# A change to a kernel

A Trainium2 kernel in raw Bass. Each change is traced through the code before it is run; then its result is given, and at the end why.

## The inputs

From the reference program:

~~~python
D_MODEL = 1024
BATCH = 1
SEQ = 1024
DEPTH = 2
N_MIXERS = 2
EXPAND = 2
D_INNER = EXPAND * D_MODEL
POOL_WINDOWS = (2, 4, 8, 16)
N_POOL_GROUPS = len(POOL_WINDOWS)
POOL_GROUP_DIM = D_INNER // N_POOL_GROUPS
SB_HEADS = 16
SB_QK_DIM = 64
SB_V_DIM = D_INNER // SB_HEADS
SB_QK_WIDTH = SB_HEADS * SB_QK_DIM
Q_BLOCK = 128
RMS_EPS = 1e-6
N_POOL_LAYERS = (DEPTH + 1) // 2
N_SB_LAYERS = DEPTH // 2
DEPTH_2 = 1
CHUNK = 64
N_MIXERS_2 = 3
N_LAYERS_A = len(range(0, DEPTH_2, N_MIXERS_2))
N_LAYERS_B = len(range(1, DEPTH_2, N_MIXERS_2))
N_LAYERS_C = len(range(2, DEPTH_2, N_MIXERS_2))
D_FF = 4 * D_MODEL
CONV_W = 4
GDN_DK = 128
GDN_DV = 128
GDN_HEADS = D_MODEL // GDN_DK
GDN_QK = GDN_HEADS * GDN_DK
GDN_V = GDN_HEADS * GDN_DV
GDN_CONV_CH = 2 * GDN_QK + GDN_V
GDN_IN = GDN_CONV_CH + GDN_V + 2 * GDN_HEADS
S5_GROUP = 16
S5_GROUPS = D_MODEL // S5_GROUP
S5_STATE = 64
M2_INNER = 2 * D_MODEL
M2_HEAD_DIM = 64
M2_HEADS = M2_INNER // M2_HEAD_DIM
M2_GROUPS = 8
def setup_inputs(seed=0):
    out = dict(first_inputs(seed))
    for name, value in second_inputs(seed + 1).items():
        if name != "x":
            out[name + "_2"] = value
    return out
def setup_inputs(seed=0):
    import zlib
    import numpy as np
    out = dict(_drawn_inputs(seed))
    spreads = {}
    factors = {'pool_scale': 4.441,
     'norm_mix_g_2': 3.075,
     'norm_mlp_g_2': 11.326,
     'gdn_o_norm_g_2': 17.82,
     'final_norm_g_2': 7.672}
    for name, (base, spread) in spreads.items():
        noise = np.random.default_rng([zlib.crc32(name.encode()), seed]).standard_normal(out[name].shape)
        drawn = base * np.exp(spread * noise) if base else spread * noise
        out[name] = __import__('jax').numpy.asarray(drawn.astype(out[name].dtype))
    for name, factor in factors.items():
        out[name] = (out[name] * factor).astype(out[name].dtype)
    return out
~~~

## The kernel

This version passes the check below. Parts that the changes do not touch are left out, as marked.

~~~python
import concourse.bass as bass
from concourse import mybir
from concourse.alu_op_type import AluOpType as ALU
from contextlib import ExitStack, contextmanager
import numpy as np
F32, F32R = mybir.dt.float32, mybir.dt.float32r
ACT = mybir.ActivationFunctionType
P = 128
S, D, DI = 1024, 1024, 2048
HALF = 512
KC, TT = D // P, S // P
GROUPS, WINDOWS = 4, (2, 4, 8, 16)
PAD = max(WINDOWS)
EPS = 1e-6
class Tally:
    def __init__(self, start=0):
        self.base, self.n, self.turn, self.per = start, 0, None, 0
    def add(self, k=1):
        self.n += k
        return self.value()
    def value(self, ahead=0):
        v = self.base + self.n + ahead
        assert v > 0 or self.turn is None
        return v if self.turn is None else self.turn * self.per + v
    @property
    def fixed(self):
        return self.base + self.n
@contextmanager
def turns(engine, count, per_turn):
    with engine.Fori(0, count) as i:
        for tally, per in per_turn:
            assert tally.turn is None and tally.n == 0 or tally.turn is None
            tally.base, tally.n, tally.turn, tally.per = tally.base + tally.n, 0, i, per
        yield i
        for tally, per in per_turn:
            assert tally.n == per, (tally.n, per)
    for tally, per in per_turn:
        tally.base, tally.n, tally.turn, tally.per = tally.base + per * count, 0, None, 0
# ... lines 39 to 42 left out
def build(nc, t, out):
    ctx = ExitStack()
    with ctx:
        at = [16640]
        def place(name, shape, dt=F32, offset=None):
            size = int(np.prod(shape[1:])) * 4
            if offset is None:
                offset = at[0]
# ... lines 51 to 53 left out
        def sem(name):
            return ctx.enter_context(nc.semaphore(name))
        raw = [place(f"weights_raw_{s}", [P, KC * P]) for s in range(2)]
        w_hi = [place(f"weights_hi_{s}", [P, KC * P], F32R) for s in range(2)]
        w_lo = [place(f"weights_lo_{s}", [P, KC * P], F32R) for s in range(2)]
        inv = place("inv_rms", [P, S])
        gains = place("norm_gains", [P, 6, KC])
        ident = place("identity", [P, P])
        mean_of = place("mean_matrix", [P, P])
        eps_col = place("eps_column", [P, 3])
        A_hi = place("state_a_hi", [P, KC, S], F32R)
        A_lo = place("state_a_lo", [P, KC, S], F32R)
        free0 = at[0]
# ... lines 67 to 95 left out
        y_early = [nc.alloc_sbuf_tensor_at(f"mixed_early_{c}", [P, S], F32, offset=x.manual_sbuf_range[0])
                   for c, x in enumerate([q_stack[0], k_stack_hi[0], k_stack_lo[0], v_hi[0], v_lo[0]])]
        at[0] = free0
        hacc_o = place("stream_again", [P, KC, S])
        B_hi, B_lo = place("state_b_hi", [P, KC, S], F32R), place("state_b_lo", [P, KC, S], F32R)
# ... lines 101 to 109 stand in the diff
        x_sum = nc.alloc_sbuf_tensor_at("x_square_sum", [P, TT], F32, offset=pool_lo.manual_sbuf_range[0] + 3 * D * 4)
        pool_sum, pool_square = pool_hi.manual_sbuf_range[0] + 2 * S * 4, pool_lo.manual_sbuf_range[0] + 2 * S * 4
        pool_sum = nc.alloc_sbuf_tensor_at("pool_square_sum", [P, S], F32, offset=pool_sum)
        pool_square = [nc.alloc_sbuf_tensor_at(f"pool_square_{s}", [P, S], F32, offset=pool_square + s * S * 4) for s in range(2)]
        at[0] = free0
# ... lines 115 to 132 left out
        gT8 = nc.alloc_sbuf_tensor_at("g_T", [8, S], F32, offset=XT.manual_sbuf_range[0])
        GT8 = nc.alloc_sbuf_tensor_at("log_decay_T", [8, TT, P], F32, offset=oT.manual_sbuf_range[0])
        reset = nc.alloc_sbuf_tensor_at("chunk_reset", [8, TT, P], F32, offset=NT.manual_sbuf_range[0])
        sp8 = nc.alloc_sbuf_tensor_at("softplus_T", [8, S], F32, offset=QD.manual_sbuf_range[0])
        at[0] = max(at[0], free0 + 28 * S * 4)
# ... lines 138 to 140 left out
        head_par = place("head_parameters", [8, 4])
        last_row = place("last_row_ones", [P, P])
        g_dram = nc.dram_tensor("log_decay_dram", (HEADS, S), F32).ap()
# ... lines 144 to 149 stand in the diff
        weights_hi, weights_lo = sem("weights_hi_done"), sem("weights_lo_done")
        bank_full, bank_free = sem("bank_full"), sem("bank_free")
        consts_landed, consts_made, dve_step = sem("consts_landed"), sem("consts_made"), sem("dve_step")
# ... lines 153 to 177 left out
        mix_chunk, mix_squared, mix_summed, mix_mean = sem("mix_chunk_final"), sem("mix_squared"), sem("mix_summed"), sem("mix_mean")
# ... lines 179 to 181 left out
        last_chunk, last_squared, last_summed, last_mean = sem("last_chunk_final"), sem("last_squared"), sem("last_summed"), sem("last_mean")
        last_scaled, last_turned, last_copied, last_root = sem("last_gained"), sem("last_turned"), sem("last_copied"), sem("last_root")
        out_by_dve, out_by_act = sem("out_scaled_by_vector"), sem("out_scaled_by_scalar")
        blocks_saved, blocks_back, inverse_saved, x_blocks = sem("blocks_saved"), sem("blocks_back"), sem("inverse_saved"), sem("x_blocks")
        block_step, row_asked = sem("block_step"), sem("row_asked")
        p_pe, p_dve, p_act, p_pool = sem("prep_products"), sem("prep_vector"), sem("prep_scalar"), sem("prep_masked")
        row_landed, silu_in, silu_done, conv_step = sem("row_landed"), sem("silu_in"), sem("silu_done"), sem("conv_step")
# ... lines 189 to 194 stand in the diff
        POOL_PREP = ["dsub", "maskD", "Db", "x0", "xb", "knc"]
        PE_MAIN = (["P4", "T3", "Q4", "turn_v", "P5", "T4", "Q5", "P6", "T5", "Q6", "T6"]
                   + [f"{x}{c}" for c in range(TT) for x in "KUS" if c or x != "K"] + ["osums"])
# ... lines 198 to 200 left out
        EVENTS = {("pe", 0): (d_pe, PE_MAIN), ("dve", 0): (d_dve, DVE_MAIN), ("act", 0): (d_act, ACT_MAIN),
                  ("pe", 1): (p_pe, PE_PREP), ("dve", 1): (p_dve, DVE_PREP), ("act", 1): (p_act, ACT_PREP), ("pool", 1): (p_pool, POOL_PREP)}
        class Events:
            def __init__(self, engine, mine):
                self.engine, self.mine, self.head, self.prep, self.next = engine, mine, 0, 0, [0, 0]
            def at(self, who, name):
                kind = 0 if (who, 0) in EVENTS and name in EVENTS[who, 0][1] else 1
# ... lines 208 to 215 left out
            def did(self, name, ins):
                kind = 0 if (self.mine, 0) in EVENTS and name in EVENTS[self.mine, 0][1] else 1
                s, names = EVENTS[self.mine, kind]
                assert names[self.next[kind] % len(names)] == name, (name, names[self.next[kind] % len(names)])
# ... lines 220 to 226 stand in the diff
        OUT_K, OUT_AT, OUT_HOPS = KC - 1, 6, 25
        def out_triples(hop):
            return [(x // OUT_K, x % OUT_K) for x in range(8 * OUT_K) if OUT_AT + x * OUT_HOPS // (8 * OUT_K) == hop]
# ... lines 230 to 247 left out
        w_up, w_down = rows(t["mlp_w1_2"]), rows(t["mlp_w2_2"])
        block = ctx.enter_context(nc.Block())
        @block.sync
        def _(sp):
            def load_x(j):
                sp.dma_start(x_in[:, 2 * j:2 * j + 2, :], x_nat[:, 2 * j:2 * j + 2, :]).then_inc(x_landed[j], 16)
            def vec(dst, src, landed=consts_landed):
                sp.dma_start(dst, src, allow_slow_non_contiguous=True).then_inc(landed, 16)
            tile = Tally()
            def load(src, k, asked=None):
                slot = tile.fixed % 2
                sp.wait_ge(weights_lo, tile.value(1))
                if asked:
                    sp.sem_inc(asked, 1)
                sp.dma_start(raw[slot][:, :].rearrange("p (k n) -> p k n", k=k), src).then_inc(weights_landed[slot], 16)
                tile.add()
# ... lines 264 to 424 left out
            sp.dma_start(stream_dram, hacc_o[:, :, :]).then_inc(stream_saved, 16)
            ev.prep = 1
            def next_row(e):
                ev.now("dve", "qd")
                sp.sem_inc(row_asked, 1)
# ... lines 430 to 450 left out
            for c in range(4):
                sp.wait_ge(yg_lo, c + 1)
                load_stream(hacc_o, c)
            load_out2(3)
            for c in range(4, KC - 1):
                sp.wait_ge(yg_lo, c + 1)
                load_stream(hacc_o, c)
            load_out2(4)
            load(w_out2[:, KC - 1:KC, :], 1)
            load_out2(5)
            sp.wait_ge(yg_lo, KC)
# ... lines 462 to 472 stand in the diff
                sp.dma_start(out_rows[:, c, :], out_nat[:, c, :]).then_inc(out_stored, 16)
            sp.wait_ge(out_stored, 16 * TT)
        N_CONSTS = 11 + GROUPS * (PAD + 1)
        @block.gpsimd
        def _(pool):
            pool.memset(ident[:, :], 0.0).then_inc(consts_made, 1)
            pool.memset(mean_of[:, :], 1.0 / D).then_inc(consts_made, 1)
# ... lines 480 to 516 left out
            for c in range(TT):
                pool.wait_ge(x_squared, c + 1)
                pool.tensor_tensor(x_diag[:, c, :], ident[:, :], x_sum[:, c:c + 1].to_broadcast([P, P]), ALU.mult).then_inc(x_diagonal, 1)
            sum_squares(pool_chunk, pool_squared, pool_summed, pool_sum, pool_square)
            z_r, sc_r, gt_r, pst = Tally(3), Tally(), Tally(), Tally()
            def mask(n):
# ... lines 523 to 528 left out
                pool.sem_inc(mask_begun, 1)
# ... lines 530 to 547 left out
            def gate(b, h):
                if h == 0:
                    pool.wait_ge(gate_sig_done, gt_r.add())
                hs = slice(h * HALF, h * HALF + HALF)
# ... lines 552 to 649 left out
        def _(pe):
# ... lines 651 to 653 left out
            def gemm(kc, cols, rhs, ready=None):
                slot = tile.fixed % 2
                pe.wait_ge(weights_lo, tile.value(3))
                tile.add()
                for m in range(cols):
                    for h in range(2):
                        bank = half.fixed % 4
                        pe.wait_ge(bank_free, half.value(1))
                        half.add()
                        for k in range(kc):
                            if ready and m == h == 0:
                                ready()
                            at = (k * cols + m) * P
                            hi, lo = rhs(k, slice(h * HALF, h * HALF + HALF))
                            whi, wlo = w_hi[slot][:, at:at + P], w_lo[slot][:, at:at + P]
                            pe.matmul(psum[:, bank, :], whi, hi, start=(k == 0), stop=False)
                            pe.matmul(psum[:, bank, :], whi, lo, start=False, stop=False)
                            last = pe.matmul(psum[:, bank, :], wlo, hi, start=False, stop=(k == kc - 1))
                        last.then_inc(bank_full, 1)
            A = lambda k, c: (A_hi[:, k, c], A_lo[:, k, c])
# ... lines 674 to 683 left out
            def first_part(slot, h, k):
                bank, at = 2 * slot + h, k * P
                hi, lo = A(k, slice(h * HALF, h * HALF + HALF))
                whi, wlo = w_hi[slot][:, at:at + P], w_lo[slot][:, at:at + P]
# ... lines 688 to 933 left out
            def out2_tile(between):
# ... lines 935 to 937 left out
                for first, end in ((0, OUT_K), (OUT_K, KC)):
                    for h in range(2):
                        bank = (half.fixed + h) % 4
                        if first == 0:
                            pe.wait_ge(bank_free, half.value(1 + h))
                        for k in range(first, end):
                            if h == 0 and k == OUT_K:
                                pe.wait_ge(yg_lo, KC)
                            hi, lo = A(k, slice(h * HALF, h * HALF + HALF))
                            whi, wlo = w_hi[slot][:, k * P:k * P + P], w_lo[slot][:, k * P:k * P + P]
# ... lines 948 to 1051 left out
            gemm_part(base[0], 1, 0, KC, A)
            with turns(pe, HEADS - 1, [(tile, 4), (half, 8), (blk, 16 * P // BLK)]) as e:
# ... lines 1054 to 1057 left out
            v_silu[0] = 4 * HEADS - 1
            assert half.fixed % 4 == 2
            head("last")
# ... lines 1061 to 1067 stand in the diff
                kp[0] += 1
            def up(first=False):
                for m in range(KC):
                    gemm(KC, 1, Bs, paced if first and m == 0 else None)
# ... lines 1072 to 1105 stand in the diff
            sdone, nd, npe = Tally(), Tally(), Tally()
            gi, pi, yi = Tally(), Tally(), Tally()
            def split_weights(done):
                slot = tile.fixed % 2
                tile.add()
                act.wait_ge(weights_landed[slot], landed[slot].add(16))
                if done is not None:
                    act.wait_ge(bank_full, done)
                act.activation(w_hi[slot][:, :], raw[slot][:, :], ACT.Copy).then_inc(weights_hi, 1)
            def root(dst, mean, which):
                act.activation(dst, mean, ACT.Ln, bias=eps_col[:, which:which + 1]).then_inc(norm_act, 1)
                act.wait_ge(norm_act, nd.add())
                act.activation(dst, dst, ACT.Exp, scale=-0.5).then_inc(norm_act, 1)
# ... lines 1119 to 1123 left out
            for n in range(2 * KC):
                k, hs = n % KC, slice(n // KC * HALF, n // KC * HALF + HALF)
                act.wait_ge(x_copied, n + 1)
                act.activation(A_hi[:, k, hs], hacc[:, k, hs], ACT.Copy, scale=gains[:, 0, k:k + 1]).then_inc(state_hi, 1)
                if n % 2:
# ... lines 1129 to 1132 left out
                    act.activation(x_square[c % 2][:, :], x_in[:, c, :], ACT.Square, accum_out=x_sum[:, c:c + 1]).then_inc(x_squared, 1)
# ... lines 1134 to 1137 left out
            def group(last, first=False):
                for step in range(14):
# ... lines 1140 to 1147 left out
                    if step < 8 and step % 2 == 0:
                        act.wait_ge(pooled_in, pi.add())
                        act.activation(pool_hi[:, step // 2, :], win[0][:, PAD:], ACT.Copy).then_inc(pooled_hi_done, 1)
# ... lines 1151 to 1153 left out
                    elif step == 8 or step == 9:
                        for c in range(2):
                            act.wait_ge(y_in, yi.add())
                            if step == 9 and c == 0:
                                act.wait_ge(bank_full, halves.value())
                            act.activation((yA_hi, pool_hi)[step - 8][:, c, :], gated[:, 2 * (step - 8) + c, :], ACT.Copy).then_inc(y_hi_done, 1)
# ... lines 1160 to 1250 left out
            for c in range(KC):
# ... lines 1252 to 1255 left out
                for w in range(2):
                    if c >= 2:
                        act.wait_ge(mid_summed, 2 * c - 3 + w)
                    act.activation((squares_o if c else y_stage)[w][:, :], hacc_o[:, c, :], ACT.Square,
                                   scale=gains[:, 2, c:c + 1] if w else 1.0).then_inc(mid_squared, 1)
# ... lines 1261 to 1285 left out
            rl = Tally()
# ... lines 1287 to 1402 left out
            def next_state(i):
                c = CHUNK_ORDER[i]
                act.wait_ge(mix_chunk, i + 1)
                act.activation(B_hi[:, c, :], hacc_o[:, c, :], ACT.Copy, scale=gains[:, 4, c:c + 1]).then_inc(state_hi, 1)
                act.wait_ge(mix_summed, i + 1)
                act.activation(mix_square[:, :], hacc_o[:, c, :], ACT.Square).then_inc(mix_squared, 1)
            split_weights(halves.value())
            halves.add(8)
            for i in range(KC):
                next_state(i)
# ... lines 1413 to 1442 stand in the diff
            act.activation(inv_col[:, :], inv_col[:, :], ACT.Exp, scale=-0.5).then_inc(last_root, 1)
# ... lines 1444 to 1450 stand in the diff
            tile, half = Tally(), Tally()
            sth, npe, nact = Tally(), Tally(), Tally()
            gs, phd, yhd = Tally(), Tally(), Tally()
# ... lines 1454 to 1456 left out
            def split_weights():
                slot = tile.fixed % 2
                dve.wait_ge(weights_hi, tile.add())
                dve.tensor_tensor(w_lo[slot][:, :], raw[slot][:, :], w_hi[slot][:, :].bitcast(F32), ALU.subtract).then_inc(weights_lo, 1)
            def take():
                bank = half.fixed % 4
                dve.wait_ge(bank_full, half.add())
                return psum[:, bank, :]
            dve.sem_inc(weights_lo, 2)
            dve.sem_inc(bank_free, 4)
            dve.sem_inc(logits_taken, 3)
            dve.sem_inc(a_turned, 4)
            dve.sem_inc(a_lo_done, 2)
            dve.sem_inc(values_done, 2)
            dve.sem_inc(o_taken, 1)
            dve.sem_inc(y_saved, 16)
# ... lines 1473 to 1476 left out
            def x_rest(n):
                k, hs = n % KC, slice(n // KC * HALF, n // KC * HALF + HALF)
                dve.wait_ge(state_hi, sth.add())
                dve.scalar_tensor_tensor(out=A_lo[:, k, hs], in0=hacc[:, k, hs], scalar=gains[:, 0, k:k + 1],
                                         in1=A_hi[:, k, hs].bitcast(F32), op0=ALU.mult, op1=ALU.subtract).then_inc(state_lo, 1)
# ... lines 1482 to 1490 left out
            dve.sem_inc(stream_done, 1)
# ... lines 1492 to 1494 left out
            def state_rest(c):
                dve.wait_ge(state_hi, sth.add())
                dve.scalar_tensor_tensor(out=A_lo[:, c, :], in0=hacc[:, c, :], scalar=gains[:, 1, c:c + 1],
                                         in1=A_hi[:, c, :].bitcast(F32), op0=ALU.mult, op1=ALU.subtract).then_inc(state_lo, 1)
# ... lines 1499 to 1580 left out
            def rest_of_weights(n, b):
# ... lines 1582 to 1584 left out
                hi = aT_hi[r][:, 0:w // P, c * P:c * P + P].bitcast(F32)
                dve.tensor_tensor(aT_lo[r][:, 0:w // P, c * P:c * P + P], psum[:, 5 + n % 2, 0:w].rearrange("p (j q) -> p j q", q=P), hi,
                                  ALU.subtract).then_inc(a_lo_done, 1)
            def take2():
                bank = half.fixed % 2
                dve.wait_ge(bank_full, half.add())
                return psum[:, bank, :]
            def stage(h, dst, done):
                src = take2()
                hs = slice(h * HALF, h * HALF + HALF)
# ... lines 1595 to 1609 left out
            def take_gate(b, h, free=True):
# ... lines 1611 to 1613 left out
                hs = slice(h * HALF, h * HALF + HALF)
# ... lines 1615 to 1618 left out
            def take_o(b, h):
                dve.wait_ge(sb_gate_silu, gsl.add())
                hs = slice(h * HALF, h * HALF + HALF)
# ... lines 1622 to 1742 left out
            did("sp", dve.tensor_tensor(sp8[:, :], sp8[:, :], gT8[:, :], ALU.max))
# ... lines 1744 to 1820 left out
            def add_to(hacc, m, h, src):
                dst = hacc[:, m, h * HALF:h * HALF + HALF]
                dve.tensor_tensor(dst, dst, src, ALU.add).then_inc(bank_free, 1)
# ... lines 1824 to 1947 left out
            def take_chunk(i):
# ... lines 1949 to 1951 left out
                dve.wait_ge(bank_free, half.value(4))
                dve.sem_inc(mix_chunk, 1)
            def next_rest(i):
                c = CHUNK_ORDER[i]
                dve.wait_ge(state_hi, sth.add())
                dve.scalar_tensor_tensor(out=B_lo[:, c, :], in0=hacc_o[:, c, :], scalar=gains[:, 4, c:c + 1],
                                         in1=B_hi[:, c, :].bitcast(F32), op0=ALU.mult, op1=ALU.subtract).then_inc(state_lo, 1)
# ... lines 1959 to 1969 left out
            for i in range(5, KC):
                if i < KC - 1:
                    split_weights()
                c = CHUNK_ORDER[i]
# ... lines 1974 to 2018 stand in the diff
        'gdn_w_out_2', 'final_norm_g_2']
_OUTS = [((1, 1024, 1024), 'float32')]
# ... lines 2021 to 2036 left out
~~~

## The check

Each version is built for the chip and then run in the instruction-level simulator with its race detector on. The run must end, and the outputs must be finite and agree with the reference within bounds. A version can fail by a data race, a semaphore race, a deadlock, NaN or inf, wrong values, a read of memory that it has not written, or a refusal by the build. The simulator fills memory that was never written with NaN and refuses most reads of bytes that still belong to an earlier tile. The race detector takes semaphore waits and drains, with what follows from them, as order. Queue order serves between TensorE's matmuls and transposes, except in the row-tile case below; on another engine it does not order a compute instruction's write after an earlier compute instruction's read, whatever the distance. It also counts as data races, when nothing orders them, two engines on one PSUM bank and 32-partition quadrant, reads included; two matmuls from different row tiles of one tiling mode into one bank and quadrant; and two Pool instructions in which different Q7 cores both read or both write the same 16 partitions, the cores being counted from each operand's start partition. A wait on an engine's compute instruction covers its earlier compute instructions. Most reads of SBUF or PSUM bytes last written under another tensor's name are refused, padding included.

## Change 1, to the kernel above

~~~diff
--- before.py
+++ after.py
@@ -101,9 +101,27 @@
         y_stage = [place(f"mixed_staged_{s}", [P, S]) for s in range(2)]
         squares_o = [place(f"squares_o_{s}", [P, S]) for s in range(2)]
         out_nat = nc.alloc_sbuf_tensor_at("out_natural", [P, TT, D], F32, offset=free0 + KC * S * 4)
-        last_gained = [nc.alloc_sbuf_tensor_at(f"last_gained_{s}", [P, S], F32, offset=B_lo.manual_sbuf_range[0] + s * S * 4) for s in range(2)]
-        last_square, last_sum = (nc.alloc_sbuf_tensor_at(n, [P, S], F32, offset=B_lo.manual_sbuf_range[0] + s * S * 4) for n, s in (("last_square", 2), ("last_square_sum", 3)))
-        inv_col = nc.alloc_sbuf_tensor_at("inv_rms_by_token", [P, TT], F32, offset=B_lo.manual_sbuf_range[0] + 4 * S * 4)
+        KB = 1024
+        a0, b0, tail0 = A_hi.manual_sbuf_range[0], free0 + KC * S * 4, free0 + 3 * KC * S * 4
+        BLOCKS = ("b11", "b21", "b22", "t3", "t1", "t2", "t4")
+        PRODUCTS = ("b11", "t2", "t3", "t1", "b21", "t4", "b22")
+        block_home = {"b11": a0, "t4": a0 + 16 * KB, "b22": a0 + 32 * KB, "t2": b0, "t3": b0 + 16 * KB, "t1": b0 + 32 * KB, "b21": b0 + 48 * KB}
+        relu_in_place = {n: nc.alloc_sbuf_tensor_at(f"relu_{n}_landed", [P, 4, 2, HALF], F32, offset=block_home[n]) for n in BLOCKS}
+        relu_blk = {n: nc.alloc_sbuf_tensor_at(f"relu_{n}", [P, 4, 2, HALF], F32R, offset=block_home[n]) for n in BLOCKS}
+        relu_stage = nc.alloc_sbuf_tensor_at("relu_blocks_staged", [P, 7, 2, HALF], F32R, offset=a0 + 16 * KB)
+        relu_stage_f = nc.alloc_sbuf_tensor_at("relu_blocks_staged_f32", [P, 7, 2, HALF], F32, offset=a0 + 16 * KB)
+        r_first = nc.alloc_sbuf_tensor_at("relu_first", [P, S], F32, offset=a0 + 44 * KB)
+        down_hi = [nc.alloc_sbuf_tensor_at(f"down_weights_hi_{s}", [P, HALF], F32R, offset=a0 + (48 + 2 * s) * KB) for s in range(3)]
+        down_lo_w = [nc.alloc_sbuf_tensor_at(f"down_weights_lo_{s}", [P, HALF], F32R, offset=a0 + (54 + 2 * s) * KB) for s in range(3)]
+        WH = [x[:, :] for x in down_hi] + [x[:, c:c + HALF] for x in w_hi for c in (0, HALF)]
+        WL = [x[:, :] for x in down_lo_w] + [x[:, c:c + HALF] for x in w_lo for c in (0, HALF)]
+        row_sum = [nc.alloc_sbuf_tensor_at(f"down_weights_row_sum_{s}", [P, HALF], F32, offset=a0 + (60 + 2 * s) * KB) for s in range(2)]
+        down_raw = [[nc.alloc_sbuf_tensor_at(f"down_weights_raw_{s}", [P, KC * P], F32, offset=tail0 + 4 * s * KB) for s in range(2)], raw]
+        first_product = [nc.alloc_sbuf_tensor_at(f"first_product_{s}", [P, HALF], F32, offset=tail0 + (8 + 4 * s) * KB) for s in range(2)]
+        shared_sum = [nc.alloc_sbuf_tensor_at(f"shared_sum_{s}", [P, HALF], F32, offset=tail0 + (10 + 4 * s) * KB) for s in range(2)]
+        last_square = nc.alloc_sbuf_tensor_at("last_square", [P, S], F32, offset=tail0 + 12 * KB)
+        last_sum = nc.alloc_sbuf_tensor_at("last_square_sum", [P, S], F32, offset=inv.manual_sbuf_range[0])
+        inv_col = nc.alloc_sbuf_tensor_at("inv_rms_by_token", [P, TT], F32, offset=tail0 + 16 * KB)
         mix_sum, mix_square = squares_o
         x_square = [nc.alloc_sbuf_tensor_at(f"x_square_{s}", [P, D], F32, offset=pool_lo.manual_sbuf_range[0] + s * D * 4) for s in range(2)]
         x_diag = nc.alloc_sbuf_tensor_at("x_square_sum_diagonal", [P, TT, P], F32, offset=pool_lo.manual_sbuf_range[0] + 2 * D * 4)
@@ -144,6 +162,7 @@
         nb_dram = nc.dram_tensor("system_blocks_dram", (P // BLK, TT, BLK, BLK), F32).ap()
         xb_dram = nc.dram_tensor("inverse_blocks_dram", (P // BLK, TT, BLK, BLK), F32).ap()
         stream_dram = nc.dram_tensor("stream_dram", (P, KC, S), F32).ap()
+        r_dram = nc.dram_tensor("relu_blocks_dram", (7, P, 16, 2, HALF), F32).ap()
         y_dram = nc.dram_tensor("mixed_dram", (P, 2 * KC, S), F32).ap()
         psum = ctx.enter_context(nc.psum_tensor("banks", [P, 8, HALF], F32))
         weights_landed = [sem(f"weights_landed_{s}") for s in range(2)]
@@ -189,6 +208,11 @@
         pre_pe, pre_dve, pre_act, pre_pool, g_saved = sem("pre_products"), sem("pre_vector"), sem("pre_scalar"), sem("pre_pool"), sem("g_saved")
         c_consts, rescaled, relu_in, relu_hi, relu_lo = sem("delta_consts_landed"), sem("rescaled"), sem("relu_in"), sem("relu_hi"), sem("relu_lo")
         yg_hi, yg_lo = sem("delta_y_hi"), sem("delta_y_lo")
+        relu_sums, relu_stored, up_done = sem("relu_sums"), sem("relu_stored"), sem("up_done")
+        block_landed = {n: sem(f"relu_{n}_landed") for n in BLOCKS}
+        down_landed = [sem(f"down_weights_landed_{s}") for s in range(2)]
+        down_sums, down_split_hi, down_split_lo = sem("down_weight_sums"), sem("down_weights_hi_done"), sem("down_weights_lo_done")
+        down_done, down_copied, down_taken, down_added = sem("down_products"), sem("first_product_copied"), sem("down_products_taken"), sem("shared_sum_added")
         PE_PREP = ["k_sum0", "k_sum1", "scores_k0", "scores_k1", "q_sum0", "q_sum1", "turn_k", "scores"]
         DVE_PREP = ["kn", "NT0", "NT1", "qn", "kdec", "QD", "qd"]
         ACT_PREP = ["sqk", "expD", "expG", "k_ln0", "k_ln1", "k_root", "sqq", "q_ln0", "q_ln1", "q_root"]
@@ -220,7 +244,22 @@
                 self.next[kind] += 1
                 ins.then_inc(s, 1)
         HOPS = 34
-        MEAN_BANK = 2
+        MEAN_BANK = 1
+        DOWN = [(j, x) for x in PRODUCTS for j in (0, 1)] + [(j, x) for j in (2, 3) for x in PRODUCTS]
+        DOWN_AT = {y: q for q, y in enumerate(DOWN)}
+        TAKEN_AT = {y: n for n, y in enumerate(y for y in DOWN if y[1] != "b11")}
+        SUMS_AT = {y: n for n, y in enumerate((j, s) for j, x in DOWN for s in {"b11": ("s1", "s3", "s2"), "b21": ("s4",)}.get(x, ()))}
+        DOWN_BANK = {"b11": 0, "b21": 0, "t2": 1, "t3": 2, "t4": 2, "t1": 3, "b22": 3}
+        PAIR_IN_BANKS = {0: 3, 1: 1, 2: 0, 3: 2}
+        LEAD, N_DOWN, N_TAKEN, N_SUMS = 6, len(DOWN), len(TAKEN_AT), len(SUMS_AT)
+        LAST_ORDER = (0, 4, 1, 5, 2, 6, 7, 3)
+        def down_bank(j, x):
+            return 4 * (j == 1) + DOWN_BANK[x]
+        def down_source(j, x):
+            first, second = down_raw[j % 2]
+            lower, upper = slice(0, HALF), slice(HALF, 2 * HALF)
+            return {"b11": first[:, lower], "t2": first[:, lower], "t3": second[:, lower], "t1": row_sum[j % 2][:, :],
+                    "b21": first[:, upper], "t4": second[:, upper], "b22": first[:, upper]}[x]
         PRE_POOL = 3 + 2 * (LEVELS - LEVEL0)
         def triples(hop):
             return [(x // KC, x % KC) for x in range(64) if x * HOPS // 64 == hop]
@@ -462,11 +501,55 @@
             load_stream(hacc_o, KC - 1)
             for m in (6, 7):
                 load_out2(m)
-            with turns(sp, 4, [(tile, 16)]) as g:
-                for m in range(KC):
-                    load(w_up[:, :, bass.ds(g * D + m * P, P)], KC)
-                for m in range(KC):
-                    load(w_down[:, bass.ds(g * KC, KC), m * P:m * P + P], KC)
+            def load_up(n):
+                f = n // 8 * 8 + n % 8 // 2 + 4 * (n % 2)
+                load(w_up[:, :, f * P:f * P + P], KC)
+            def store_blocks(n):
+                for ready, part in ((2, slice(0, 3)), (4, slice(3, 7))):
+                    sp.wait_ge(relu_lo, 4 * n + ready)
+                    sp.dma_start(r_dram[part, :, n, :, :].rearrange("i p w n -> p i w n"), relu_stage_f[:, part, :, :]).then_inc(relu_stored, 16)
+            def load_down(g, j):
+                for w in range(2):
+                    m = j + 4 * w
+                    sp.dma_start(down_raw[j % 2][w][:, :].rearrange("p (k n) -> p k n", k=KC), w_down[:, g * KC:g * KC + KC, m * P:m * P + P]).then_inc(down_landed[j % 2], 16)
+            def load_block(g, x):
+                sp.dma_start(relu_in_place[x][:, :, :, :], r_dram[BLOCKS.index(x), :, 4 * g:4 * g + 4, :, :]).then_inc(block_landed[x], 16)
+            for n in range(3):
+                load_up(n)
+            for n in range(16):
+                if n < 15:
+                    load_up(2 * n + 3)
+                if n:
+                    store_blocks(n - 1)
+                if n < 14:
+                    load_up(2 * n + 4)
+                if n == 14:
+                    sp.wait_ge(mix_mean, 1)
+                    load_down(0, 0)
+                    sp.wait_ge(relu_stored, 32 * 4)
+                    load_block(0, "b11")
+            sp.wait_ge(weights_lo, tile.value(2))
+            load_down(0, 1)
+            sp.wait_ge(up_done, 1)
+            load_block(0, "t2")
+            load_block(0, "t3")
+            store_blocks(15)
+            load_block(0, "t1")
+            load_block(0, "b21")
+            sp.wait_ge(relu_stored, 32 * 16)
+            load_block(0, "t4")
+            load_block(0, "b22")
+            for g in range(4):
+                for j, last in ((2, 0), (3, 1)):
+                    sp.wait_ge(down_split_lo, N_DOWN * g + DOWN_AT[last, "b22"] + 1)
+                    load_down(g, j)
+                if g < 3:
+                    for j, last in ((0, 2), (1, 3)):
+                        sp.wait_ge(down_split_lo, N_DOWN * g + DOWN_AT[last, "b22"] + 1)
+                        load_down(g + 1, j)
+                    for x in PRODUCTS:
+                        sp.wait_ge(down_done, N_DOWN * g + DOWN_AT[3, x] + 1)
+                        load_block(g + 1, x)
             for by, n, c in ((out_by_dve, 1, 0), (out_by_act, 1, 5), (out_by_dve, 2, 1), (out_by_dve, 3, 2), (out_by_act, 2, 6),
                              (out_by_dve, 4, 3), (out_by_act, 3, 7), (out_by_dve, 5, 4)):
                 sp.wait_ge(by, n)
@@ -1061,7 +1144,6 @@
             gemm(1, 4, lambda k, c: A(OUT_K, c))
             for m in range(5, KC):
                 gemm(KC, 1, A)
-            rl = Tally()
             kp = [0]
             def paced():
                 pe.wait_ge(state_lo, st_lo.value(max(CHUNK_ORDER.index(k) for k in range(kp[0] + 1)) + 1))
@@ -1072,34 +1154,63 @@
                     if first and m == 0:
                         st_lo.add(KC)
                         mean_square(4, mix_sum, mix_square, mix_summed, mix_squared, mix_mean)
-            def down():
-                for m in range(KC):
-                    gemm(KC, 1, A, (lambda: pe.wait_ge(relu_lo, rl.add())) if m == 0 else None)
             up(True)
-            down()
-            with turns(pe, 2, [(tile, 16), (half, 32), (rl, KC)]):
+            with turns(pe, 3, [(tile, KC), (half, 2 * KC)]):
                 up()
-                down()
-            def turn_chunk(c):
-                pe.wait_ge(last_scaled, c + 1)
-                if c >= 2:
-                    pe.wait_ge(last_copied, c - 1)
+            def turn_chunk(i):
+                c = LAST_ORDER[i]
+                pe.wait_ge(last_scaled, i + 1)
+                if i >= 2:
+                    pe.wait_ge(last_copied, i - 1)
                 for t in range(TT):
-                    last = pe.transpose(psum[:, 4 + 2 * (c % 2) + t // 4, (t % 4) * P:(t % 4) * P + P], last_gained[c % 2][:, t * P:t * P + P], ident[:, :])
+                    last = pe.transpose(psum[:, 4 + 2 * (i % 2) + t // 4, (t % 4) * P:(t % 4) * P + P], hacc_o[:, c, t * P:t * P + P], ident[:, :])
                 last.then_inc(last_turned, 1)
-            up()
-            for m in range(KC):
-                gemm(KC, 1, A, (lambda: pe.wait_ge(relu_lo, rl.add())) if m == 0 else None)
-                if m:
-                    turn_chunk(m - 1)
-            assert half.fixed % 4 == MEAN_BANK
-            pe.wait_ge(bank_free, half.value(1))
+            split, landed, taken, copied = Tally(), Tally(), Tally(), Tally()
+            def down(kind):
+                turn_at = {16: 0, 17: 1, 18: 2, 19: 3, 24: 4, 25: 5} if kind == "last" else {}
+                for q, (j, x) in enumerate(DOWN):
+                    before = PAIR_IN_BANKS[j]
+                    def wait_taken(pair, product):
+                        pe.wait_ge(down_taken, taken.value(TAKEN_AT[pair, product] + 1 - N_TAKEN * (pair == before and j < 2)))
+                    pe.wait_ge(down_split_lo, split.value(q + 1))
+                    if j == 0:
+                        pe.wait_ge(block_landed[x], landed.value(16))
+                    if kind == "first" and j == 0 and x in ("b11", "t2", "t3", "t1"):
+                        pe.wait_ge(bank_free, half.value(1 + (DOWN_BANK[x] - half.fixed) % 4))
+                    elif x in ("b11", "t3", "t1"):
+                        if kind != "first" or j != 1:
+                            wait_taken(before, {"b11": "b21", "t3": "t4", "t1": "b22"}[x])
+                    elif x == "b21":
+                        pe.wait_ge(down_copied, copied.value(j + 1))
+                    elif x in ("t4", "b22"):
+                        pe.wait_ge(down_taken, taken.value(TAKEN_AT[j, {"t4": "t3", "b22": "t1"}[x]] + 1))
+                    bank, onto = down_bank(j, x), x in ("b21", "t4", "b22")
+                    for k in range(4):
+                        whi, wlo = WH[q % 7][:, k * P:k * P + P], WL[q % 7][:, k * P:k * P + P]
+                        hi, lo = relu_blk[x][:, k, 0, :], relu_blk[x][:, k, 1, :]
+                        pe.matmul(psum[:, bank, :], whi, hi, start=(k == 0 and not onto), stop=False, skip_group_check=True)
+                        pe.matmul(psum[:, bank, :], whi, lo, start=False, stop=False, skip_group_check=True)
+                        last = pe.matmul(psum[:, bank, :], wlo, hi, start=False, stop=(k == 3), skip_group_check=True)
+                    last.then_inc(down_done, 1)
+                    if q in turn_at:
+                        if turn_at[q] == 1:
+                            pe.wait_ge(down_taken, taken.value(TAKEN_AT[1, "b22"] + 1))
+                        turn_chunk(turn_at[q])
+                split.add(N_DOWN)
+                landed.add(16)
+                taken.add(N_TAKEN)
+                copied.add(4)
+            down("first")
+            with turns(pe, 2, [(split, N_DOWN), (landed, 16), (taken, N_TAKEN), (copied, 4)]):
+                down("mid")
+            down("last")
+            turn_chunk(6)
             for part, x in enumerate((last_sum, last_square)):
                 pe.wait_ge(*((last_squared, KC) if part else (last_summed, KC)))
                 for c in range(TT):
                     last = pe.matmul(psum[:, MEAN_BANK, c:c + 1], x[:, c * P:c * P + P], mean_of[:, 0:1], start=(part == c == 0), stop=(part == 1), skip_group_check=True)
             last.then_inc(last_mean, 1)
-            turn_chunk(KC - 1)
+            turn_chunk(7)
         @block.scalar
         def _(act):
             tile, landed, halves = Tally(), [Tally(), Tally()], Tally()
@@ -1413,30 +1524,73 @@
                 if i in (2, 4, 5):
                     split_weights(halves.value())
                     halves.add(2)
-            ri = Tally()
-            def mlp_turn(last_turn, first=False):
-                for m in range(2 * KC):
-                    if not (last_turn and m == 2 * KC - 1):
+            ri, rs = Tally(), Tally()
+            prod, sums, came = Tally(), Tally(), [Tally(), Tally()]
+            def down_weights_hi(b, first=False):
+                over, (j, x) = b // N_DOWN, DOWN[b % N_DOWN]
+                if not first or b >= 7:
+                    act.wait_ge(down_done, prod.value(b - 6))
+                elif b >= 3:
+                    act.wait_ge(bank_full, halves.value(2 * (b >= 5)))
+                if x == "b11":
+                    act.wait_ge(down_landed[j % 2], came[j % 2].value(64 * over + 32 * (j // 2 + 1)))
+                elif x == "t2":
+                    act.wait_ge(down_sums, sums.value(N_SUMS * over + SUMS_AT[j, "s2"] + 1))
+                elif x == "b22":
+                    act.wait_ge(down_sums, sums.value(N_SUMS * over + SUMS_AT[j, "s4"] + 1))
+                act.activation(WH[b % 7], down_source(j, x), ACT.Copy).then_inc(down_split_hi, 1)
+            def up_pair(first=False, last=False):
+                for w in range(2):
+                    if not (last and w):
                         split_weights(halves.value())
                     halves.add(2)
-                    if first and m == 0:
+                    if first and w == 0:
                         act.wait_ge(mix_mean, 1)
                         root(inv[:, :], two_banks(4), 0)
-                    if m < KC:
-                        act.wait_ge(relu_in, ri.add())
-                        act.activation(A_hi[:, m, :], y_stage[m % 2][:, :], ACT.Copy).then_inc(relu_hi, 1)
-                    elif last_turn:
-                        c = m - KC
-                        act.wait_ge(last_chunk, c + 1)
-                        act.wait_ge(last_summed, c + 1)
-                        act.activation(last_square[:, :], hacc_o[:, c, :], ACT.Square).then_inc(last_squared, 1)
-                        if c >= 2:
-                            act.wait_ge(last_turned, c - 1)
-                        act.activation(last_gained[c % 2][:, :], hacc_o[:, c, :], ACT.Copy, scale=gains[:, 5, c:c + 1]).then_inc(last_scaled, 1)
-            mlp_turn(False, True)
-            with turns(act, 2, [(tile, 16), (landed[0], 128), (landed[1], 128), (halves, 32), (ri, KC)]):
-                mlp_turn(False)
-            mlp_turn(True)
+                if last:
+                    for b in range(5):
+                        down_weights_hi(b, True)
+                ri.add(2)
+                act.wait_ge(relu_in, ri.value())
+                act.activation(relu_stage[:, 0, 0, :], r_first[:, 0:HALF], ACT.Copy).then_inc(relu_hi, 1)
+                act.activation(relu_stage[:, 1:3, 0, :], relu_stage_f[:, 1:3, 1, :], ACT.Copy).then_inc(relu_hi, 1)
+                for part in (3, 5):
+                    rs.add(2)
+                    act.wait_ge(relu_sums, rs.value())
+                    act.activation(relu_stage[:, part:part + 2, 0, :], relu_stage_f[:, part:part + 2, 1, :], ACT.Copy).then_inc(relu_hi, 1)
+            up_pair(first=True)
+            for n in range(3):
+                up_pair()
+            with turns(act, 2, [(tile, 8), (landed[0], 64), (landed[1], 64), (halves, 16), (ri, 8), (rs, 16)]):
+                for n in range(4):
+                    up_pair()
+            for n in range(4):
+                up_pair(last=(n == 3))
+            down_weights_hi(5, True)
+            def last_chunk_scaled(i):
+                c = LAST_ORDER[i]
+                act.wait_ge(last_chunk, i + 1)
+                act.wait_ge(last_summed, i + 1)
+                act.activation(last_square[:, :], hacc_o[:, c, :], ACT.Square).then_inc(last_squared, 1)
+                act.activation(hacc_o[:, c, :], hacc_o[:, c, :], ACT.Copy, scale=gains[:, 5, c:c + 1]).then_inc(last_scaled, 1)
+            def down(kind):
+                scale_at = {13: 0, 14: 1, 15: 2, 16: 3, 21: 4, 22: 5} if kind == "last" else {}
+                for q, (j, x) in enumerate(DOWN):
+                    if x == "b11":
+                        act.wait_ge(down_done, prod.value(q + 1))
+                        act.activation(first_product[j == 1][:, :], psum[:, down_bank(j, x), :], ACT.Copy).then_inc(down_copied, 1)
+                    if kind != "last" or q + LEAD < N_DOWN:
+                        down_weights_hi(q + LEAD, kind == "first")
+                    if q in scale_at:
+                        last_chunk_scaled(scale_at[q])
+                for tally, per in ((prod, N_DOWN), (sums, N_SUMS), (came[0], 64), (came[1], 64)):
+                    tally.add(per)
+            down("first")
+            with turns(act, 2, [(prod, N_DOWN), (sums, N_SUMS), (came[0], 64), (came[1], 64)]):
+                down("mid")
+            down("last")
+            last_chunk_scaled(6)
+            last_chunk_scaled(7)
             act.wait_ge(last_mean, 1)
             act.activation(inv_col[:, :], psum[:, MEAN_BANK, 0:TT], ACT.Ln, bias=eps_col[:, 0:1]).then_inc(last_root, 1)
             act.wait_ge(last_root, 1)
@@ -1444,7 +1598,7 @@
             act.wait_ge(last_root, 2)
             act.wait_ge(last_copied, KC)
             for t in range(5, TT):
-                act.activation(out_nat[:, t, :], out_nat[:, t, :], ACT.Copy, scale=inv_col[:, t:t + 1]).then_inc(out_by_act, 1)
+                act.activation(out_nat[:, t, :].rearrange("p (k n) -> p k n", k=KC), hacc_o[:, :, t * P:t * P + P], ACT.Copy, scale=inv_col[:, t:t + 1]).then_inc(out_by_act, 1)
         @block.vector
         def _(dve):
             step = Tally()
@@ -1974,45 +2128,120 @@
                 dve.wait_ge(stream_back[c % 2], back[c % 2].add(16))
                 take_chunk(i)
                 next_rest(i)
-            rh, rl = Tally(), Tally()
-            def mlp_turn(last_turn, first=False):
-                for m in range(2 * KC):
-                    if not (last_turn and m == 2 * KC - 1):
+            rin, rh, rs, rst = Tally(), Tally(), Tally(), Tally()
+            prod, rounded, sums, copied, taken, added = Tally(), Tally(), Tally(), Tally(), Tally(), Tally()
+            def down_weights_lo(b):
+                over, (j, x) = b // N_DOWN, DOWN[b % N_DOWN]
+                src = down_source(j, x)
+                dve.wait_ge(down_split_hi, rounded.value(b + 1))
+                dve.tensor_tensor(WL[b % 7], src, WH[b % 7].bitcast(F32), ALU.subtract).then_inc(down_split_lo, 1)
+                first, second = down_raw[j % 2]
+                if x == "b11":
+                    dve.tensor_tensor(row_sum[j % 2][:, :], second[:, 0:HALF], second[:, HALF:2 * HALF], ALU.add).then_inc(down_sums, 1)
+                    dve.tensor_tensor(second[:, 0:HALF], first[:, 0:HALF], second[:, 0:HALF], ALU.subtract).then_inc(down_sums, 1)
+                    dve.wait_ge(down_sums, sums.value(N_SUMS * over + SUMS_AT[j, "s1"] + 1))
+                    dve.tensor_tensor(first[:, 0:HALF], row_sum[j % 2][:, :], first[:, 0:HALF], ALU.subtract).then_inc(down_sums, 1)
+                elif x == "b21":
+                    dve.tensor_tensor(first[:, HALF:2 * HALF], first[:, HALF:2 * HALF], first[:, 0:HALF], ALU.subtract).then_inc(down_sums, 1)
+            def up_pair(first=False, last=False):
+                for w in range(2):
+                    if not (last and w):
                         split_weights()
-                    if first and m == 0:
+                    if first and w == 0:
                         dve.wait_ge(norm_act, nact.add(2))
-                    if m < KC:
-                        r = y_stage[m % 2]
-                        for h in range(2):
-                            src = take()
-                            hs = slice(h * HALF, h * HALF + HALF)
-                            dve.tensor_tensor(r[:, hs], src, inv[:, hs], ALU.mult).then_inc(bank_free, 1)
-                        dve.wait_ge(bank_free, half.value(4))
-                        dve.scalar_tensor_tensor(out=r[:, :], in0=r[:, :], scalar=0.0, in1=r[:, :], op0=ALU.max, op1=ALU.mult).then_inc(relu_in, 1)
-                        dve.wait_ge(relu_hi, rh.add())
-                        dve.tensor_tensor(A_lo[:, m, :], r[:, :], A_hi[:, m, :].bitcast(F32), ALU.subtract).then_inc(relu_lo, 1)
-                    else:
-                        for h in range(2):
-                            add_to(hacc_o, m - KC, h, take())
-                        if last_turn:
-                            c = m - KC
-                            dve.wait_ge(bank_free, half.value(4))
-                            dve.sem_inc(last_chunk, 1)
-                            if c:
-                                copy_turned(c - 1)
-            def copy_turned(c):
-                dve.wait_ge(last_turned, c + 1)
-                b = 4 + 2 * (c % 2)
-                dve.tensor_copy(out_nat[:, :, c * P:c * P + P], psum[:, b:b + 2, :].rearrange("p b (t n) -> p (b t) n", n=P)).then_inc(last_copied, 1)
-            mlp_turn(False, True)
-            with turns(dve, 2, [(tile, 16), (half, 32), (rh, KC)]):
-                mlp_turn(False)
-            mlp_turn(True)
+                    if last and w:
+                        for b in range(5):
+                            down_weights_lo(b)
+                    if w and not first:
+                        dve.wait_ge(relu_stored, rst.add(32))
+                    for h in range(2):
+                        src = take()
+                        if last and w and h:
+                            dve.sem_inc(up_done, 1)
+                        hs = slice(h * HALF, h * HALF + HALF)
+                        dve.tensor_tensor(relu_stage_f[:, 1 + h, 1, :] if w else r_first[:, hs], src, inv[:, hs], ALU.mult).then_inc(bank_free, 1)
+                    dve.wait_ge(bank_free, half.value(4))
+                    r = relu_stage_f[:, 1:3, 1, :] if w else r_first[:, :]
+                    dve.scalar_tensor_tensor(out=r, in0=r, scalar=0.0, in1=r, op0=ALU.max, op1=ALU.mult).then_inc(relu_in, 1)
+                rin.add(2)
+                dve.wait_ge(relu_in, rin.value())
+                r11, r12, r21, r22 = r_first[:, 0:HALF], r_first[:, HALF:2 * HALF], relu_stage_f[:, 1, 1, :], relu_stage_f[:, 2, 1, :]
+                t3, t1, t2, t4 = (relu_stage_f[:, 3 + s, 1, :] for s in range(4))
+                dve.tensor_tensor(t1, r12, r11, ALU.subtract).then_inc(relu_sums, 1)
+                dve.tensor_tensor(t3, r22, r12, ALU.subtract).then_inc(relu_sums, 1)
+                dve.wait_ge(relu_sums, rs.value(1))
+                dve.tensor_tensor(t2, r22, t1, ALU.subtract).then_inc(relu_sums, 1)
+                dve.wait_ge(relu_sums, rs.value(3))
+                dve.tensor_tensor(t4, r21, t2, ALU.subtract).then_inc(relu_sums, 1)
+                rs.add(4)
+                dve.wait_ge(relu_hi, rh.add())
+                dve.tensor_tensor(relu_stage[:, 0, 1, :], r11, relu_stage_f[:, 0, 0, :], ALU.subtract).then_inc(relu_lo, 1)
+                for part in (1, 3, 5):
+                    dve.wait_ge(relu_hi, rh.add())
+                    dve.tensor_tensor(relu_stage[:, part:part + 2, 1, :], relu_stage_f[:, part:part + 2, 1, :], relu_stage_f[:, part:part + 2, 0, :], ALU.subtract).then_inc(relu_lo, 1)
+            up_pair(first=True)
+            for n in range(3):
+                up_pair()
+            with turns(dve, 2, [(tile, 8), (half, 16), (rin, 8), (rh, 16), (rs, 16), (rst, 128)]):
+                for n in range(4):
+                    up_pair()
+            for n in range(4):
+                up_pair(last=(n == 3))
+            down_weights_lo(5)
+            def copy_turned(i):
+                c, b = LAST_ORDER[i], 4 + 2 * (i % 2)
+                dve.wait_ge(last_turned, i + 1)
+                dve.tensor_copy(hacc_o[:, c, :], psum[:, b:b + 2, :].rearrange("p b n -> p (b n)")).then_inc(last_copied, 1)
+            def take_product(q):
+                j, x = DOWN[q]
+                if x == "b11":
+                    return
+                s, bank = int(j == 1), psum[:, down_bank(j, x), :]
+                c11, c12, c21, c22 = (hacc_o[:, j + 4 * m, h * HALF:h * HALF + HALF] for m in range(2) for h in range(2))
+                u, v = shared_sum[s][:, :], first_product[s][:, :]
+                mine = taken.value(TAKEN_AT[j, x] + 1)
+                dve.wait_ge(down_done, prod.value(q + 1))
+                if x == "t2":
+                    dve.wait_ge(down_copied, copied.value(j + 1))
+                    dve.tensor_tensor(u, v, bank, ALU.add).then_inc(down_taken, 1)
+                    dve.wait_ge(down_taken, mine)
+                    for c in (c12, c21):
+                        dve.tensor_tensor(c, c, u, ALU.add).then_inc(down_added, 1)
+                elif x == "t3":
+                    dve.tensor_tensor(v, u, bank, ALU.add).then_inc(down_taken, 1)
+                    dve.wait_ge(down_taken, mine)
+                    dve.tensor_tensor(c22, c22, v, ALU.add).then_inc(down_added, 1)
+                else:
+                    if x == "t1":
+                        dve.wait_ge(down_added, added.value(3 * ADDED_AT[j]))
+                    c = {"t1": c22, "b21": c11, "t4": c21, "b22": c12}[x]
+                    dve.tensor_tensor(c, c, bank, ALU.add).then_inc(down_taken, 1)
+            ADDED_AT = {0: 2, 1: 2, 2: 3, 3: 4}
+            def down(kind):
+                final_at = {12: (0, "b22", 2), 13: (1, "b22", 2), 20: (2, "b22", 2), 26: (3, "t4", 1), 27: (3, "b22", 1)} if kind == "last" else {}
+                copy_at = {17: 0, 18: 1, 19: 2, 20: 3, 25: 4, 26: 5} if kind == "last" else {}
+                for q in range(N_DOWN):
+                    take_product(q)
+                    if q in final_at:
+                        j, x, n = final_at[q]
+                        dve.wait_ge(down_taken, taken.value(TAKEN_AT[j, x] + 1))
+                        dve.sem_inc(last_chunk, n)
+                    if kind != "last" or q + LEAD < N_DOWN:
+                        down_weights_lo(q + LEAD)
+                    if q in copy_at:
+                        copy_turned(copy_at[q])
+                for tally, per in ((prod, N_DOWN), (rounded, N_DOWN), (sums, N_SUMS), (copied, 4), (taken, N_TAKEN), (added, 12)):
+                    tally.add(per)
+            down("first")
+            with turns(dve, 2, [(prod, N_DOWN), (rounded, N_DOWN), (sums, N_SUMS), (copied, 4), (taken, N_TAKEN), (added, 12)]):
+                down("mid")
+            down("last")
+            copy_turned(6)
             copy_turned(KC - 1)
             dve.wait_ge(last_copied, KC)
             dve.wait_ge(last_root, 2)
             for t in range(5):
-                dve.tensor_scalar(out_nat[:, t, :], out_nat[:, t, :], inv_col[:, t:t + 1], None, ALU.mult).then_inc(out_by_dve, 1)
+                dve.tensor_scalar(out_nat[:, t, :].rearrange("p (k n) -> p k n", k=KC), hacc_o[:, :, t * P:t * P + P], inv_col[:, t:t + 1], None, ALU.mult).then_inc(out_by_dve, 1)
     return nc
 _INS = ['x', 'norm_g', 'pool_w_in', 'pool_w', 'pool_scale', 'pool_w_out', 'sb_w_in', 'sb_w_out', 'norm_f', 'norm_mix_g_2',
         'norm_mlp_g_2', 'mlp_w1_2', 'mlp_w2_2', 'gdn_w_in_2', 'gdn_conv_w_2', 'gdn_a_log_2', 'gdn_dt_bias_2', 'gdn_o_norm_g_2',
~~~

### Trace

**Step 1. The diff, hunk by hunk.**
- Allocation: new views over `A_hi`/`A_lo` (`relu_blk`, `relu_stage`, `r_first`, `down_hi`, `row_sum`), over `B_hi`/`B_lo` (`t2`, `t3`, `t1`, `b21`), and over the staging tail (`down_raw[0]`, `first_product`, `shared_sum`, `last_square`, `inv_col`). `last_sum` goes over `inv`.
- `r_dram` is added, with new semaphores and the tables `DOWN`, `DOWN_AT`, `TAKEN_AT`, `SUMS_AT`. `MEAN_BANK` becomes 1.
- SP: up tiles load in pairs (f, f+4), relu blocks are stored and reloaded, and down weights load per j.
- PE: seven products per output pair replace the plain down gemm. Transposes read `hacc_o`.
- ACT: hi splits, product copies, and an in-place gain on `hacc_o`.
- DVE: relu pairs, relu sums, weight sums, and recombination. Outputs are scaled from `hacc_o`.

**Step 2. Algebra.** Is the seven-product scheme right? The relu side gives t1 = r12-r11, t3 = r22-r12, t2 = r22-t1, t4 = r21-t2, which is the negated usual fourth sum. The weight side gives s1 = A21+A22, s3 = A11-A21, s2 = s1-A11, s4 = A12-s2. Results are c11 = b11+b21, u = b11+t2, c21 = u+t3+t4, c12 = u+t1+b22, c22 = u+t3+t1.
- Bank 0 accumulates b21 on b11, bank 2 t4 on t3, bank 3 b22 on t1. `take_product` would count t1 in c12 if it reads bank 3 after b22: t1 goes to c22 alone, and b22, accumulated onto t1, brings t1 into c12.
- c12 receives u, then t1+b22. c21 receives u, then t3+t4. c22 receives v = u+t3, then t1. c11 receives b11+b21. All four close.

**Step 3. Pair indexing.** `f = n // 8 * 8 + n % 8 // 2 + 4 * (n % 2)` gives 0,4,1,5,2,6,3,7, then 8,12. So w=0 is the lower k and w=1 the upper, and store n holds k = n%4 of group n//4. The reload `4 * g:4 * g + 4` matches.

**Step 4. Space.** In units from `a0`: b11 0-16 KiB, stage 16-44, `r_first` 44-48, split weights 48-60, row sums 60-64. That fits the 64 KiB of A exactly. b22 at 32-48 overlays the stage and `r_first`, and its load follows `wait_ge(relu_stored, 32 * 16)`. The tail ends at `tail0 + 16 KiB + 32`: 16640 + 24576 + 4096 + about 1228 + 65536 + 98304 + 16416 = about 226800, below 229376, leaving about 2.5 KiB.

**Step 5. Stage reuse against the stores.** Could DVE overwrite `relu_stage_f[:, 1:3, 1, :]` while a store reads it? Pair n runs `dve.wait_ge(relu_stored, rst.add(32))` at w=1, so pair 1 waits for 32 and pair 15 for 480. Both earlier stores must have landed. Mixed completions cannot fill the count, since pair n's stores follow that wait through `relu_lo`.

**Step 6. `r_first` between pairs.** Which wait lies between its last DVE read and the next DVE write?
- Pair 0 ends with `dve.tensor_tensor(relu_stage[:, 0, 1, :], r11, ...)`, which reads `r_first[:, 0:HALF]`. Waits on `relu_hi` 2, 3, 4 follow. ACT's increments there depend on `relu_in` 2 and `relu_sums` 2, 4, all raised by DVE instructions before that read. They do not cover it.
- Pair 1, w=0: `split_weights()` waits for `weights_hi` of tile 3. Its load is SP's `load_up(3)` at n=0, ahead of any `store_blocks`. ACT's split follows relu_hi 4. Again no dependency on `relu_lo`.
- `rst.add(32)` stands under `if w and not first`, so it is not met at w=0.
- `take()` waits for `bank_full` of tile 2. Splits run one tile ahead, so tile 2 was split in pair 0 at w=1, before the relu sums. PE could finish it without anything newer from DVE. Its banks were freed in pair 0 w=0.
- DVE then writes `r_first[:, hs]`, h=0. `bank_free, half.value(4)` comes only after both writes.

So a DVE read and a later DVE write of one buffer have only queue order between them. The check states that this is no order off TensorE, whatever the distance. The removed loop alternated `y_stage[m % 2]`, and the intervening `bank_free` wait covered the older read. The single `r_first` loses that. A middle pair (5 to 6) and the last (14 to 15) have the same shape.

**Step 7. Weight sums.** In `down_weights_lo` for b11, s1 reads `second[:, 0:HALF]` into `row_sum`, and the next instruction writes `second[:, 0:HALF]`. The `wait_ge(down_sums, ... "s1" ...)` comes after that write, guarding only s2. For s2 it does cover the lo subtraction's read of `first` lower. For b21, the lo subtraction reads `first[:, HALF:]` and the very next instruction overwrites `first[:, HALF:]` with no wait between. These are two more unordered pairs, first at b=0 and at b21's first position (b=8).

**Step 8. In-place gain.** `last_chunk_scaled` runs `act.activation(last_square, hacc_o[:, c, :], Square)`, then writes `hacc_o[:, c, :]` in place with no wait on `last_squared`. The old code wrote `last_gained`. The Pool reader is covered by `last_summed`, but the ACT Square is not.

**Step 9. Product recombination.** For t3, v is rewritten after t2 read it. t2 waited `down_taken, mine` after `u = v + bank`, so that closes. `last_square` overlays `first_product[1]` and `shared_sum[1]`. At q=13 the first Square waits `last_chunk` 1, raised at DVE's q=12, after j=1's t3 at q=5. DVE's wait for `down_taken` of (0, b22) covers it.

**Step 10. PSUM banks.** j=1 uses banks 4-7, the other pairs 0-3. Transposes use 4-7 only in the last down, and `turn_at` 1 waits for (1, b22). Transpose 0 (q=16) uses banks 4 and 5, which hold j=1's b11/b21 and t2. Its `last_scaled` wait follows `last_chunk` 1, hence DVE past q=12, where b21 of j=1 (q=9) is taken. Mean bank 1 was last used by t2 of j=3, taken before chunk 7 is squared.

**Step 11. Progress.** DVE and ACT lead by `LEAD = 6` over seven slots. ACT at q writes slot b=q+6 after `down_done` b-6 = q's predecessor count, which PE can reach with splits already made. At n=14, SP waits on `mix_mean` and `relu_stored` 128, both long met. No cycle appears in the printed lines.

**Step 12. Weighing.** Algebra, space, banks and progress hold. Four same-engine write-after-read pairs have no wait. The `r_first` pair comes first, at the second up pair, and depends on no timing. Likely the adjacent s1/s3, b21/s4 and Square/gain pairs would fall the same way. The forecast is a reported data race in SBUF, on `r_first` or one of the others.

Verdict before the run: it fails with a data race (chance of passing: 14 in 100).

### Result

The version read memory that it had not written, or went out of bounds.

~~~text
RuntimeError: Attempt to read data for sbuf tensor relu_blocks_staged_f32_133 (id: 90) accessed memory that's potentially conflicting with
  - relu_blocks_staged_132 (line 111, 
~~~

## Trying a fix

The message, cut after "(line 111, ", says a read of `relu_blocks_staged_f32` met bytes owned by `relu_blocks_staged`. ACT writes `relu_stage[:, 0, 0, :]`; DVE's first low-part subtraction then reads `relu_stage_f[:, 0, 0, :]`, the same bytes under the second allocation that the change added. One allocation with a `bitcast(F32)` view is needed, as for `A_hi`. The same slip follows for `relu_in_place`, filled by DMA and read by PE as `relu_blk`; both places are mended. Beyond the message, the write-after-read pairs of steps 6 to 8 get waits: `r_first`, s1/s3, b21/s4, Square/gain. Two more get them: s2 overwrites what s3 reads, and the low part of r21 overwrites what t4 reads. Existing counters supply each wait.

~~~diff
--- before.py
+++ after.py
@@ -107,8 +107,8 @@
         PRODUCTS = ("b11", "t2", "t3", "t1", "b21", "t4", "b22")
         block_home = {"b11": a0, "t4": a0 + 16 * KB, "b22": a0 + 32 * KB, "t2": b0, "t3": b0 + 16 * KB, "t1": b0 + 32 * KB, "b21": b0 + 48 * KB}
-        relu_in_place = {n: nc.alloc_sbuf_tensor_at(f"relu_{n}_landed", [P, 4, 2, HALF], F32, offset=block_home[n]) for n in BLOCKS}
         relu_blk = {n: nc.alloc_sbuf_tensor_at(f"relu_{n}", [P, 4, 2, HALF], F32R, offset=block_home[n]) for n in BLOCKS}
+        relu_in_place = {n: x[:, :, :, :].bitcast(F32) for n, x in relu_blk.items()}
         relu_stage = nc.alloc_sbuf_tensor_at("relu_blocks_staged", [P, 7, 2, HALF], F32R, offset=a0 + 16 * KB)
-        relu_stage_f = nc.alloc_sbuf_tensor_at("relu_blocks_staged_f32", [P, 7, 2, HALF], F32, offset=a0 + 16 * KB)
+        relu_stage_f = relu_stage[:, :, :, :].bitcast(F32)
         r_first = nc.alloc_sbuf_tensor_at("relu_first", [P, S], F32, offset=a0 + 44 * KB)
         down_hi = [nc.alloc_sbuf_tensor_at(f"down_weights_hi_{s}", [P, HALF], F32R, offset=a0 + (48 + 2 * s) * KB) for s in range(3)]
@@ -1573,4 +1573,5 @@
                 act.wait_ge(last_summed, i + 1)
                 act.activation(last_square[:, :], hacc_o[:, c, :], ACT.Square).then_inc(last_squared, 1)
+                act.wait_ge(last_squared, i + 1)
                 act.activation(hacc_o[:, c, :], hacc_o[:, c, :], ACT.Copy, scale=gains[:, 5, c:c + 1]).then_inc(last_scaled, 1)
             def down(kind):
@@ -2139,8 +2140,10 @@
                 if x == "b11":
                     dve.tensor_tensor(row_sum[j % 2][:, :], second[:, 0:HALF], second[:, HALF:2 * HALF], ALU.add).then_inc(down_sums, 1)
+                    dve.wait_ge(down_sums, sums.value(N_SUMS * over + SUMS_AT[j, "s1"] + 1))
                     dve.tensor_tensor(second[:, 0:HALF], first[:, 0:HALF], second[:, 0:HALF], ALU.subtract).then_inc(down_sums, 1)
-                    dve.wait_ge(down_sums, sums.value(N_SUMS * over + SUMS_AT[j, "s1"] + 1))
+                    dve.wait_ge(down_sums, sums.value(N_SUMS * over + SUMS_AT[j, "s3"] + 1))
                     dve.tensor_tensor(first[:, 0:HALF], row_sum[j % 2][:, :], first[:, 0:HALF], ALU.subtract).then_inc(down_sums, 1)
                 elif x == "b21":
+                    dve.wait_ge(down_split_lo, rounded.value(b + 1))
                     dve.tensor_tensor(first[:, HALF:2 * HALF], first[:, HALF:2 * HALF], first[:, 0:HALF], ALU.subtract).then_inc(down_sums, 1)
             def up_pair(first=False, last=False):
@@ -2155,4 +2158,6 @@
                     if w and not first:
                         dve.wait_ge(relu_stored, rst.add(32))
+                    if not w and not first:
+                        dve.wait_ge(relu_lo, rh.value())
                     for h in range(2):
                         src = take()
@@ -2175,4 +2180,5 @@
                 dve.tensor_tensor(t4, r21, t2, ALU.subtract).then_inc(relu_sums, 1)
                 rs.add(4)
+                dve.wait_ge(relu_sums, rs.value())
                 dve.wait_ge(relu_hi, rh.add())
                 dve.tensor_tensor(relu_stage[:, 0, 1, :], r11, relu_stage_f[:, 0, 0, :], ALU.subtract).then_inc(relu_lo, 1)
~~~

Writers and readers of the stage and of the blocks now share one tensor name, and DMA still sees float32 on both sides. The added waits count increments that the same engine has already issued, so they cannot close a cycle: `relu_lo` stands at 4 per pair like `rh`, and `down_split_lo` at b + 1. Space is unchanged. The risks are a build rule on float32r matmul operands filled through a float32 view, and races in later, so far unrun parts. Chance of passing: 56 in 100.

The patched version deadlocked.

~~~text
DeadlockException: Deadlock detected!
simulate(): machine quiescent with 42 timeline(s) still parked — deadlock:
  core 0 I-10804: parked on SemWait { wait: SyncWait { sync_type: semaphore, id: 104, ant_name: Some("bank_full"), wait_mode: sem_ge_imm, wait_value: Some(444), wait_reg: None }, receive_overhead_ns: 8 }
  core 0 I-10806: parked on DeviceAcquire { device: Engine { engine: Activation, component: WAIT_STAGE }, role: OTHER, parts: DeviceParts { mask: 65535, mode: 0 } }
  core 0 I-10808: parked on DeviceAcquire { device: Engine { engine: Activation, component: WAIT_STAGE }, role: OTHER, parts: DeviceParts { mask: 65535, mode: 0 } }
  core 0 I-10810: parked on DeviceAcquire { device: Engine { engine: Activation, component: WAIT_STAGE }, role: OTHER, parts: DeviceParts { mask: 65535, mode: 0 } }
[cut]
~~~

### A second try, on top of the first

The naming fault no longer shows and no race is reported; a deadlock that the read error hid is next. ACT waits for `bank_full` 444; the list is cut. Each `halves.value()` at a split counts the halves up to two tiles earlier, and `up_pair` adds 2 per tile, so after the last pair it stands at T, all halves that `gemm` ever signals. The down products signal `down_done` instead. Weights 5 and 6 ask `halves.value(2 * (b >= 5))`, T + 2, which never comes. `gemm` starts at bank 2 modulo 4, so T + 2 is a multiple of 4, as 444 is; that it is this wait is likely. Slots 3 and 4 need the tile before last, T - 2, and slots 5 and 6 need the last, T.

~~~diff
--- before.py
+++ after.py
@@ -1532,5 +1532,5 @@
                     act.wait_ge(down_done, prod.value(b - 6))
                 elif b >= 3:
-                    act.wait_ge(bank_full, halves.value(2 * (b >= 5)))
+                    act.wait_ge(bank_full, halves.value(2 * (b >= 5) - 2))
                 if x == "b11":
                     act.wait_ge(down_landed[j % 2], came[j % 2].value(64 * over + 32 * (j // 2 + 1)))
~~~

PE can reach T - 2 and T from splits already made and banks already freed, so ACT passes weights 3 to 6. Each count still covers the last PE read of the overwritten half of `w_hi` and `w_lo`. Space is unchanged. The down phase now runs past its first products for the first time: its recombination, the left-out Pool sums and the final output views are all untested, and any of them may hide a race or wrong values. Chance of passing: 62 in 100.

The patched version passed the check.

The run confirms that naming, counts, blocks and recombination satisfy the check; the patched version was not run on a chip. The smaller count cures the deadlock. The `bitcast` leaves bytes and order as they were and quiets the name check. That the run passes with the waits added for write-after-read pairs does not prove that each of them is needed. "ACT waits for `bank_full` 444": that entry names no engine, so this is a reading. Which half of `w_hi` the last up tile uses, and so which slots may take T - 2, rests on left-out lines; the last run bears the choice out.

## Why change 1 failed

The deciding rule is the check's: most reads of SBUF or PSUM bytes last written under another tensor's name are refused, DVE's low-part subtraction here among them. Before the change one allocation served both types, as in `A_hi[:, c, :].bitcast(F32)`, so writer and reader had one name. Both new pairs have the same offset, shape and 4-byte elements, and semaphores order the write before the read. By the code, a chip would read the intended values there, so for this fault only the checker objects.

The second fault is one of progress: a wait for at least a count passes only if that many increments can come. Before the change the down products went through `gemm` too and raised `bank_full`, so later counts were fed.

The trace in hindsight. No step tested names. Step 1 called the allocations "new views", and steps 4 and 5 used the pair as one buffer, although the check states the rule and both `alloc_sbuf_tensor_at` calls are printed.

Step 11's "No cycle appears in the printed lines" overlooks a wait that no increment can satisfy: it never compared the `bank_full` count at b=5 with the total that the up products reach.

Step 6 is sound on the printed lines, and the patched version waits on `relu_lo` there. Step 7's two pairs and step 8's Square and in-place gain also get waits. The steps missed two more pairs: s2 overwrites `first[:, 0:HALF]`, which s3 read with only s1 awaited, and the low part of r21 overwrites what t4 read. So step 12's count of four pairs is two short, and its claim that the `r_first` pair comes first is false: the pair of t4 and r21 already stands in the first up pair, where the wait for the second `relu_hi` of the pair follows only from `relu_in` and earlier work and does not cover t4. A pass with all these waits in place does not show step 12's claim that the adjacent pairs "would fall the same way".

Step 12 repeats that progress holds, which falls with step 11, and its forecast named a data race where the run was stopped by the refused read.

To carry over. When a change lays two tensors over the same bytes, whatever their types, follow each write to the next read of those bytes and check that both go through one tensor's name, with a bitcast where the types differ. When a loop stops feeding a semaphore, compare each later wait with the total it can reach.
